# A change to a kernel

A Trainium2 kernel in Tile for eight cores. Each change is traced through the code before it is run; then its result is given, and at the end why.

## The inputs

From the reference program:

~~~python
D_MODEL = 1024
BATCH = 1
SEQ = 1024
DEPTH = 1
N_MLSTM_HEADS = 4
MLSTM_WIDTH = D_MODEL // 2
V_HEAD_DIM = MLSTM_WIDTH // N_MLSTM_HEADS
QK_HEAD_DIM = V_HEAD_DIM // 2
QK_WIDTH = N_MLSTM_HEADS * QK_HEAD_DIM
N_GATES = 4 * N_MLSTM_HEADS
CHUNK = 128
N_FOURIER_GROUPS = 4
FOURIER_WIDTH = D_MODEL - MLSTM_WIDTH
FOURIER_GROUP_DIM = FOURIER_WIDTH // N_FOURIER_GROUPS
MIX_WIDTH = MLSTM_WIDTH + FOURIER_WIDTH
IN_SPLITS = [QK_WIDTH, QK_WIDTH, MLSTM_WIDTH, MLSTM_WIDTH, FOURIER_WIDTH, N_GATES]
IN_COLS = sum(IN_SPLITS)
D_FF = 4 * D_MODEL
N_MOD = 6
ALPHA = (2 * DEPTH) ** 0.25
BETA = (8 * DEPTH) ** -0.25
LN_EPS = 1e-5
kernel_name = "hybrid_mlstm_fnet_deepnorm_adaln_block"
_first_inputs = setup_float32
_narrow_inputs = setup_float32
~~~

The reference program's inputs, by name, type and shape, before any split over the cores:

~~~text
x: bfloat16 [1, 1024, 1024]
c: bfloat16 [1, 1024]
w_ada: bfloat16 [1, 1024, 6144]
b_ada: bfloat16 [1, 6144]
w_in: bfloat16 [1, 1024, 2064]
b_gate: bfloat16 [1, 16]
mlstm_norm_w: bfloat16 [1, 512]
w_out: bfloat16 [1, 1024, 1024]
ln1_g: bfloat16 [1, 1024]
ln1_b: bfloat16 [1, 1024]
w_ff1: bfloat16 [1, 1024, 4096]
b_ff1: bfloat16 [1, 4096]
w_ff2: bfloat16 [1, 4096, 1024]
b_ff2: bfloat16 [1, 1024]
ln2_g: bfloat16 [1, 1024]
ln2_b: bfloat16 [1, 1024]
~~~

## The kernel

This version passes the check below. Parts that the changes do not touch are left out, as marked.

~~~python
import numpy as np
import ml_dtypes
import concourse.bass as bass
import concourse.tile as tile
from concourse import mybir
from concourse.libnrt import PhysicalAddress, get_dma_mask_from_physical, logical_to_physical_core_id
from concourse.kernels.custom_comms.operand import DstId, remote_transfer
F32 = mybir.dt.float32
BF = mybir.dt.bfloat16
ALU = mybir.AluOpType
ACT = mybir.ActivationFunctionType
AX = mybir.AxisListType
ALPHA = 2 ** 0.25
EPS = 1e-5
GROUP = [list(range(8))]
# ... lines 16 to 39 left out
def _send(cc, arm, dst_phys, src, dst, sem):
    pa = PhysicalAddress.from_phys(dst_phys)
    mask = get_dma_mask_from_physical(arm.pa.phys, dst_phys)
    cc.remote_dma_fused([remote_transfer(
        dst_ids=[DstId(rid=pa.rid, pnc=pa.pnc)], dma_engine_mask=mask,
        remote_sem=sem.sem, src=src, dst=dst)])
    return bin(mask).count("1")
def _swap(tc, cc, src, dst, sem):
    n = 0
    for arm in tc.SwitchCoreId([mybir.EngineType.Pool], n=128):
        n = _send(cc, arm, _peer(arm.pa.phys), src, dst, sem)
    trig = cc.last_trigger
    cc.wait_inc(sem, n, acquire=[dst])
    return trig
def _join(tc, cc, pairs, sem):
    n = 0
    for arm in tc.SwitchCoreId([mybir.EngineType.Pool], n=256):
        h = arm.logical % 2
        n = 0
        for src, dst in pairs:
            for phys in (_peer(arm.pa.phys), arm.pa.phys):
                n += _send(cc, arm, phys, src, dst(h), sem)
    cc.wait_inc(sem, n, acquire=[dst(h) for _, dst in pairs for h in (0, 1)])
def kernel(tc, ins, outs):
    nc = tc.nc
    V, S, G, T = nc.vector, nc.scalar, nc.gpsimd, nc.tensor
    x, c = ins["x"][0], ins["c"]
    w_ada, b_ada = ins["w_ada"][0], ins["b_ada"]
    w_in, w_out = ins["w_in"][0], ins["w_out"][0]
    w1, w2 = ins["w_ff1"][0], ins["w_ff2"][0]
# ... lines 70 to 89 left out
    def after(later, earlier):
        tc.add_manual_dep(later.ins, earlier.ins.name, mybir.DependencyInfo(
            mybir.DependencyClass.Sync, mybir.DependencyReason.DATA), reason="order")
    with tc.tile_pool(name="sb", bufs=1) as sb, \
            tc.tile_pool(name="ps", bufs=8, space=bass.MemoryType.PSUM) as pp, \
            tc.manual_schedule(engines={mybir.EngineType.PE, mybir.EngineType.DVE, mybir.EngineType.Activation}):
        def bank(shape=(128, 512), dt=F32):
            return pp.tile(list(shape), dt, name="bank", tag="b")
        def st(shape, dt, name):
            return sb.tile(list(shape), dt, name=name, tag=SHARE.get(name, name))
        S.preload_act_table_set("natural_log_exp_and_others")
        xs = st([128, 1024], BF, "xs")
        idt = st([128, 416], BF, "idt")
        cdw = st([64, 2, 2, 128], BF, "cdw")
        wo = st([128, 8, 512], BF, "wo")
        wout = st([128, 8, 1024], BF, "wout")
# ... lines 106 to 112 stand in the diff
        hr = st([128, 8, 64], BF, "hr")
        abr = st([64, 8, 256], BF, "abr")
        modA = st([128, 8, 2], F32, "modA")
        modB = st([128, 8, 4], F32, "modB")
        epst = st([128, 1], F32, "epst")
        V.memset(epst[:], EPS)
# ... lines 119 to 125 left out
        nc.scalar.dma_start(out=idt[:], in_=d_id[:, :])
        idb = idt[:, 0:128]
        badaA = st([1, 256], BF, "badaA")
        badaB = st([1, 512], BF, "badaB")
        bg16 = st([128, 16], BF, "bg16")
        nc.gpsimd.dma_start(out=badaA[:], in_=b_ada[:, bass.ds(pidg * 256, 256)])
        wadaA = w2t[:, 4:6, :].rearrange("p a (b c) -> p (a b) c", c=256)
        wadaB = w2t[:, 0:4, :].rearrange("p a (b c) -> p (a b) c", c=512)
        wsrc = w_ada.rearrange("(p k) n -> p k n", k=8)
        nc.sync.dma_start(out=wadaA[:], in_=wsrc[:, :, bass.ds(pid * 256, 256)])
        nc.gpsimd.dma_start(out=bg16[:], in_=ins["b_gate"][:, :].broadcast_to([128, 16]))
        win_k = w_in.rearrange("(k p) n -> p k n", p=128)
# ... lines 138 to 140 left out
        nc.sync.dma_start(out=w16[:], in_=win_k[:, :, 2048:2064])
        nc.sync.dma_start(out=wp[:, :, 0:64], in_=win_k[:, :, bass.ds(pid * 64 + 512, 64)])
        nc.sync.dma_start(out=wp[:, :, 64:128], in_=win_k[:, :, bass.ds(pid * 64 + 1536, 64)])
        nc.sync.dma_start(out=wp[:, :, 128:192], in_=win_k[:, :, bass.ds(head * 64, 64)])
        nc.sync.dma_start(out=wp[:, :, 192:256], in_=win_k[:, :, bass.ds(head * 64 + 256, 64)])
        nc.sync.dma_start(out=badaB[:], in_=b_ada[:, bass.ds(pid * 512 + 2048, 512)])
        dft = w2t[:, 12:16, :].rearrange("p a (b c) -> p a b c", c=512)
# ... lines 148 to 158 left out
        G.memset(Mx[:], 0.0)
        ab = st([64, 8, 2, 2, 64], BF, "ab")
        V.memset(ab[:, 0, 1, 0, 0:1], 0.0)
        V.memset(ab[:, 4, 1, 0, 0:1], 0.0)
        selE = st([128, 8, 128], BF, "selE")
        G.memset(selE[:], 0.0)
        G.tensor_copy(out=selE[0:64, :, 0:64], in_=idt[0:64, 384:392].unsqueeze(2).broadcast_to([64, 8, 64]))
        G.tensor_copy(out=selE[64:128, :, 64:128], in_=idt[64:128, 392:400].unsqueeze(2).broadcast_to([64, 8, 64]))
# ... lines 167 to 181 left out
        S.activation(out=ce[:], in_=cvec[:], func=ACT.Exp, scale=-1.0)
        mv, rs = ln_stats(xs, "lnx")
        V.tensor_scalar(out=ce[:], in0=ce[:], scalar1=1.0, scalar2=None, op0=ALU.add)
        V.reciprocal(out=ce[:], in_=ce[:])
        cact = st([128, 8], BF, "cact")
        V.tensor_tensor(out=cact[:], in0=ce[:], in1=cvec[:], op=ALU.mult)
        xn = st([128, 1024], BF, "xn")
        V.tensor_scalar(out=xn[:], in0=xs[:], scalar1=mv[:, 0:1], scalar2=rs[:], op0=ALU.subtract, op1=ALU.mult)
        def gemv(w, b, n, pm, ms):
            for m in ms:
                for k in range(8):
                    T.matmul(pm[:, m:m + 1], lhsT=w[:, k, m * 128:(m + 1) * 128], rhs=cact[:, k:k + 1], start=(k == 0), stop=False)
                T.matmul(pm[:, m:m + 1], lhsT=b[0:1, m * 128:(m + 1) * 128], rhs=one1[:, 0:1], start=False, stop=True)
# ... lines 195 to 197 left out
        V.tensor_copy(out=cf[:, 0:3], in_=idt[:, 0:384].rearrange("p (a b) -> p a b", a=3))
        bigm = st([128, 2, 128], BF, "bigm")
        V.tensor_scalar(out=bigm[:], in0=cf[:, 1:3], scalar1=-30000.0, scalar2=30000.0, op0=ALU.mult, op1=ALU.add)
# ... lines 201 to 212 left out
        V.tensor_copy(out=modm[:], in_=pm1[:])
        V.memset(cf[:, 3], 1.0)
        V.tensor_copy(out=cf[:, 4], in_=idt[:, 127::-1])
        idf, triF, triB, ones, flip = [cf[:, i, :] for i in range(5)]
        negm = st([64, 16], F32, "negm")
        V.tensor_copy(out=negm[:], in_=idt[0:64, 400:416])
        selM = st([128, 2, 8], F32, "selM")
        G.tensor_copy(out=selM[:, 0], in_=selE[:, :, 0])
        G.tensor_copy(out=selM[:, 1], in_=selE[:, :, 64])
        def mask(d):
# ... lines 223 to 234 left out
        with tc.collective(replica_groups=GROUP, shared_outs=[h_[:] for h_ in hall] + [modA[:], gall[:]], sems=6) as cc:
            def send_h(i):
                return cc.remote_dma_broadcast_einops(hall[i][:], hown[:, 2 * i:2 * i + 2].rearrange("p k s -> p (k s)"), remote_sem=cc.sems[2 + i], repeat="R p f -> S p R f")
            i0 = cc.remote_dma_broadcast_einops(modA[:], modm[:], remote_sem=cc.sems[0], repeat="R p f -> S p R f")
            ih = [send_h(0), send_h(1)]
            cc.wait_inc(cc.sems[0], i0, acquire=[modA[:]])
# ... lines 241 to 258 left out
            bqk = st([128, 3], F32, "bqk")
# ... lines 260 to 266 left out
            i3 = cc.remote_dma_broadcast_einops(gall[:], gown[:], remote_sem=cc.sems[1], repeat="R p f -> S p R f")
            trig_g = cc.last_trigger
            ih += [send_h(2), send_h(3)]
            for i in range(4):
                if i == 2:
                    cc.wait_inc(cc.sems[1], i3, acquire=[gall[:]])
                cc.wait_inc(cc.sems[2 + i], ih[i], acquire=[hall[i][:]])
        after(nc.sync.dma_start(out=dft[:], in_=d_t[:, :].rearrange("p (a b c) -> p a b c", a=4, b=2)), trig_g)
        wos = w_out.rearrange("(k p) n -> p k n", p=128)
        for k in range(8):
            G.tensor_scalar(out=hmo[:, k], in0=hown[:, k], scalar1=sc1[:, k:k + 1], scalar2=mA[:, k:k + 1], op0=ALU.mult, op1=ALU.add)
        vz = [bank((128, 4, 128)), bank((128, 4, 128))]
# ... lines 279 to 289 left out
        V.tensor_copy(out=gates[:].rearrange("p d g (c o) -> p c (d g) o", o=1),
                      in_=gall[:].rearrange("p c (g h) -> p c g h", h=4)[:, :, :, bass.ds(headv, 1)])
# ... lines 292 to 294 left out
        V.scalar_tensor_tensor(out=af[:], in0=fgate, scalar=-1.0, in1=fgate, op0=ALU.mult, op1=ALU.max)
        S.activation(out=af[:], in_=af[:], func=ACT.Exp, scale=-1.0)
        S.activation(out=af[:], in_=af[:], func=ACT.Ln, bias=1.0)
        lf = st([128, 2, 8], F32, "lf")
        V.scalar_tensor_tensor(out=lf[:], in0=fgate, scalar=0.0, in1=af[:], op0=ALU.min, op1=ALU.subtract)
        onesv = cf[:, 3, 0:7]
        V.tensor_tensor_scan(out=px[:, 0, 1:8], data0=onesv, data1=lf[:, 0, 0:7], initial=0.0, op0=ALU.mult, op1=ALU.add)
        V.tensor_tensor_scan(out=px[:, 1, 6::-1], data0=onesv, data1=lf[:, 1, 7:0:-1], initial=0.0, op0=ALU.mult, op1=ALU.add)
        Fp = bank((128, 2, 8))
        T.matmul(Fp[:], lhsT=ones, rhs=px[:], start=True, stop=False, skip_group_check=True)
        for d, tr in ((0, triF), (1, triB)):
            T.matmul(Fp[:, d, :], lhsT=tr, rhs=lf[:, d, :], start=False, stop=(d == 1), skip_group_check=True)
        proj(2)
        Fs = st([128, 2, 8], F32, "Fs")
        V.tensor_copy(out=Fs[:], in_=Fp[:])
        a4 = a2[:, 0:144].rearrange("p (d x) -> p d x", x=72)[:, :, 0:64].rearrange("p d (b e) -> p d b e", e=32)[:, :, :, 0:8]
        V.tensor_tensor(out=a4, in0=igate.unsqueeze(2).broadcast_to([128, 2, 2, 8]), in1=Fs[:].unsqueeze(2).broadcast_to([128, 2, 2, 8]), op=ALU.subtract)
        At = bank((64, 128))
# ... lines 313 to 319 left out
        S.activation(out=ko[:], in_=qk[64:128, :], func=ACT.Identity, bias=bqk[64:128, 0:1])
        S.activation(out=qo[:], in_=qk[0:64, :], func=ACT.Identity, bias=bqk[0:64, 1:2], scale=0.125)
        Ml = st([64, 128], F32, "Ml")
        V.tensor_tensor_scan(out=Ml[:], data0=At[:], data1=zer[:], initial=0.0, op0=ALU.max, op1=ALU.max)
        dg = st([16, 16], F32, "dg")
        V.tensor_scalar(out=dg[:], in0=idf[0:16, 0:16], scalar1=Ml[0:16, 127:128], scalar2=None, op0=ALU.mult)
        Xp = bank((64, 16))
        T.matmul(Xp[:], lhsT=ones[0:16, 0:64], rhs=dg[:], start=True, stop=True)
        V.tensor_tensor(out=xm[:, 0:16], in0=Xp[:], in1=negm[:], op=ALU.add)
        pmx = st([64, 1], F32, "pmx")
        V.tensor_reduce(out=pmx[:], in_=xm[:], axis=AX.X, op=ALU.max)
        dgp = st([16, 16], F32, "dgp")
        V.tensor_scalar(out=dgp[:], in0=idf[0:16, 0:16], scalar1=pmx[0:16], scalar2=None, op0=ALU.mult)
        Md = st([64, 128], F32, "Md")
        DD = st([128, 128], BF, "DD")
        V.tensor_scalar(out=Md[:], in0=Ml[:], scalar1=pmx[:], scalar2=pmx[:], op0=ALU.max, op1=ALU.subtract)
        V.tensor_copy(out=DD[0:64], in_=Md[:])
        V.tensor_tensor(out=DD[32:64], in0=Md[32:64], in1=DD[32:64], op=ALU.subtract)
        V.tensor_copy(out=DD[64:128], in_=DD[0:64, ::-1])
        proj(3, "v")
        proj(4, "v")
        pmb = bank((128, 16))
        T.matmul(pmb[:], lhsT=ones[0:16, :], rhs=dgp[:], start=True, stop=True)
        exb = st([128, 2, 8], F32, "exb")
        V.tensor_tensor(out=exb[:], in0=a4[:, :, 0, :], in1=pmb[:].rearrange("p (d c) -> p d c", d=2), op=ALU.subtract)
# ... lines 345 to 347 left out
        with tc.collective(replica_groups=GROUP, shared_outs=[qT[:], kT[:]], sems=1, alternate_barrier_sems=True) as cc:
            _join(tc, cc, [(ko[:], lambda h: kT[:, 512 * h:512 * h + 512]),
                                  (qo[:], lambda h: qT[0:64, 512 * h:512 * h + 512]),
                                  (qo[:], lambda h: qT[64:128, 512 * h:512 * h + 512])], cc.sems[0])
        S.copy(out=Atc[:], in_=At[:])
        nA = st([64, 128], F32, "nA")
        LA = st([128, 128], BF, "LA")
        qev = S.activation(out=nA[:], in_=Atc[:], func=ACT.Identity, bias=pmx[:], scale=-1.0)
        S.activation(out=LA[0:64], in_=Atc[:], func=ACT.Identity, bias=pmx[:], scale=-1.0)
        for d_ in (
# ... lines 358 to 364 stand in the diff
        V.tensor_scalar(out=dg2[:, 0], in0=idf[0:16, 0:16], scalar1=Mx[0:16, 127:128], scalar2=None, op0=ALU.mult)
        V.tensor_scalar(out=dg2[:, 1], in0=idf[0:16, 0:16], scalar1=Md[0:16, 127:128], scalar2=-1.0, op0=ALU.mult, op1=ALU.mult)
        V.tensor_copy(out=Mx[64:96], in_=Mx[0:32, ::-1])
        P = st([128, 2, 8, 128], BF, "P")
        eS = st([128, 1024], BF, "eS")
        qS = st([128, 1024], BF, "qS")
        def build_P(hf, d, full=False):
            Mb = masks.pop((hf, d)) if (hf, d) in masks else mask(d)
            if full:
                T.matmul(Mb[:], lhsT=LA[:], rhs=selE[:, 4 * hf:4 * hf + 4, 64 * d:64 * d + 1].broadcast_to([128, 4, 128]), start=False, stop=False, skip_group_check=True)
            for q in range(4):
                T.matmul(Mb[:, q, :], lhsT=selE[:, 4 * hf + q, 64 * d:64 * d + 1].broadcast_to([128, 128]), rhs=DD[:], start=False, stop=(q == 3), skip_group_check=True)
            if full:
                S.activation(out=P[:, d, 4 * hf:4 * hf + 4], in_=Mb[:], func=ACT.Exp, scale=-1.0)
            else:
                for q in range(4):
                    S.activation(out=P[:, d, 4 * hf + q], in_=Mb[:, q], func=ACT.Exp, scale=-1.0, bias=exb[:, d, 4 * hf + q:4 * hf + q + 1])
        def build_eS(hf):
            eb = bank((128, 4, 128))
            for q in range(4):
                T.matmul(eb[:, q, :], lhsT=selE[:, 4 * hf + q, :], rhs=DD[:], start=True, stop=True)
            S.activation(out=eS[:, 512 * hf:512 * hf + 512], in_=eb[:].rearrange("p a b -> p (a b)"), func=ACT.Exp, scale=-1.0)
        proj(6, "v")
        build_P(0, 0)
        V.tensor_tensor(out=LA[32:64], in0=nA[32:64], in1=LA[32:64], op=ALU.subtract)
        V.tensor_copy(out=LA[64:128], in_=LA[0:64, ::-1])
        xp = bank((128, 3, 16))
        T.matmul(xp[:, 0:2, :], lhsT=ones[0:16, :], rhs=dg2[:], start=True, stop=True)
        T.matmul(xp[:, 2, :], lhsT=Mx[:], rhs=selM[:].rearrange("p d c -> p (d c)"), start=True, stop=True)
        proj(7, "v")
        ex = st([128, 3, 16], F32, "ex")
        V.tensor_tensor(out=ex[:, 0].rearrange("p (d c) -> p d c", d=2), in0=a4[:, :, 0, :], in1=xp[:, 0, :].rearrange("p (d c) -> p d c", d=2), op=ALU.subtract)
# ... lines 397 to 411 stand in the diff
        G.tensor_tensor(out=zp[:, 1], in0=zs[:, 0:4], in1=zs[:, 4:8], op=ALU.subtract)
        with tc.collective(replica_groups=GROUP, shared_outs=[abr[:], hr[:], modB[:]], sems=3) as cc:
            kp = bank((128, 8, 64), BF)
            for ch in range(8):
                T.transpose(kp[:, ch, :], kT[:, ch * 128:(ch + 1) * 128], idb[0:64, 0:64])
            ks = st([128, 8, 64], BF, "ks")
            V.tensor_copy(out=ks[:], in_=kp[:])
            wv = st([128, 8, 2, 65], BF, "wv")
            for d in range(2):
                V.tensor_tensor(out=wv[:, :, d, :], in0=vaug[:], in1=exs[:, 0, d, :].unsqueeze(2).broadcast_to([128, 8, 65]), op=ALU.mult)
# ... lines 422 to 424 left out
            for hf in range(2):
                sp = bank((128, 4, 128))
                for q in range(4):
                    cs = slice((4 * hf + q) * 128, (4 * hf + q) * 128 + 128)
                    T.matmul(sp[:, q, :], lhsT=kT[:, cs], rhs=qT[0:64, cs], start=True, stop=True)
# ... lines 430 to 459 stand in the diff
            modb = st([128, 32], BF, "modb")
            g1b = st([128, 1024], BF, "g1b")
            g2b = st([128, 1024], BF, "g2b")
            def mod_row(dst, n0):
                for hf in range(2):
                    gb = bank((128, 4, 128))
                    for q in range(4):
                        n = n0 + 4 * hf + q
                        T.matmul(gb[:, q, :], lhsT=modb[:, n:n + 1].broadcast_to([128, 128]), rhs=idb, start=True, stop=True)
                    S.activation(out=dst[:, 512 * hf:512 * hf + 512], in_=gb[:].rearrange("p a b -> p (a b)"), func=ACT.Identity, bias=1.0)
            def weigh(hf, d, eng):
                eng.tensor_tensor(out=Sw[:, d, 4 * hf:4 * hf + 4], in0=Ssb[:, 4 * hf:4 * hf + 4], in1=P[:, d, 4 * hf:4 * hf + 4], op=ALU.mult)
            weigh(0, 0, V)
            V.tensor_copy(out=C[:, 0], in_=kv[:, 0])
            for i in range(1, 7):
                V.scalar_tensor_tensor(out=C[:, i], in0=C[:, i - 1], scalar=dec[:, i:i + 1], in1=kv[:, i], op0=ALU.mult, op1=ALU.add)
                if i == 3:
                    V.tensor_tensor(out=qS[:], in0=qT[:], in1=eS[:], op=ALU.mult)
                    V.tensor_copy(out=Cb[:, 0:4], in_=C[:, 0:4])
# ... lines 479 to 507 stand in the diff
            def num(pairs):
                nb = [bank((128, 4, 65)) for _ in pairs]
                for q in range(4):
                    for (hf, d), b_ in zip(pairs, nb):
# ... lines 512 to 519 left out
            def div(nm):
                for hf in range(2):
                    sl = slice(4 * hf, 4 * hf + 4)
                    for d in range(2):
                        dp = nm[hf, d][:, :, 64:65]
                        V.scalar_tensor_tensor(out=den[:, sl, d:d + 1], in0=dp, scalar=-1.0, in1=flv[:, sl, d:d + 1], op0=ALU.mult, op1=ALU.max)
                for hf in range(2):
                    sl = slice(4 * hf, 4 * hf + 4)
                    for d in range(2):
                        V.tensor_tensor(out=den[:, sl, d:d + 1], in0=nm[hf, d][:, :, 64:65], in1=den[:, sl, d:d + 1], op=ALU.max)
                V.reciprocal(out=den[:], in_=den[:])
                for hf in range(2):
                    sl = slice(4 * hf, 4 * hf + 4)
                    for d in range(2):
                        V.tensor_tensor(out=hd[:, sl, d], in0=nm[hf, d][:, :, 0:64], in1=den[:, sl, d].unsqueeze(2).broadcast_to([128, 4, 64]), op=ALU.mult)
                return V.tensor_tensor(out=hs_[:], in0=hd[:, :, 0], in1=hd[:, :, 1], op=ALU.add)
            def scale_wout(k, eng):
# ... lines 537 to 576 stand in the diff
            for j in range(2):
# ... lines 578 to 588 stand in the diff
        hrs = st([128, 4], F32, "hrs")
        yn = st([128, 4, 128], BF, "yn")
        for h in range(4):
            V.bn_stats(out=hst[:, h], in_=hrv[:, h])
        for h in range(4):
            V.bn_aggr(out=hmv[:, h], in_=hst[:, h])
        S.activation(out=hrs[:].unsqueeze(2), in_=hmv[:, :, 1:2], func=ACT.Ln, bias=epst[:])
        S.activation(out=hrs[:], in_=hrs[:], func=ACT.Exp, scale=-0.5)
        gate = st([128, 512], BF, "gate")
        V.tensor_tensor(out=gate[:], in0=sg[:], in1=rows["mlstm_norm_w"][:], op=ALU.mult)
        scale_wout(0, V)
        hnb = st([128, 4], F32, "hnb")
        V.scalar_tensor_tensor(out=hnb[:].unsqueeze(2), in0=hmv[:, :, 0:1], scalar=-1.0, in1=hrs[:].unsqueeze(2), op0=ALU.mult, op1=ALU.mult)
        for h in range(4):
            if h < 2:
# ... lines 604 to 609 stand in the diff
        for h in range(4):
# ... lines 611 to 617 stand in the diff
                self.s, self.q, self.c = st([128, 2], F32, name + "_s"), st([128, 2], F32, name + "_q"), st([128, 6], F32, name + "_c")
                self.junk = st([128, 512], BF, name + "_j")
                self.mean, self.rs = self.c[:, 1:2], self.c[:, 5:6]
            def half(self, hf, src):
# ... lines 622 to 624 left out
                else:
                    V.tensor_scalar(out=self.mean, in0=self.s[:, 0:1], scalar1=self.s[:, 1:2], scalar2=1.0 / 1024, op0=ALU.add, op1=ALU.mult)
                S.activation(out=self.junk[:], in_=src, func=ACT.Square, scale=1.0 / 32, bias=c[:, 0:1], accum_out=self.q[:, hf:hf + 1])
            def shift(self):
                c = self.c
                V.scalar_tensor_tensor(out=c[:, 2:3], in0=c[:, 0:1], scalar=32.0, in1=self.mean, op0=ALU.mult, op1=ALU.add)
                V.tensor_scalar(out=c[:, 3:4], in0=c[:, 2:3], scalar1=c[:, 2:3], scalar2=None, op0=ALU.mult)
            def finish(self):
                c = self.c
                V.tensor_scalar(out=c[:, 4:5], in0=self.q[:, 0:1], scalar1=self.q[:, 1:2], scalar2=c[:, 3:4], op0=ALU.add, op1=ALU.subtract)
                S.activation(out=self.rs, in_=c[:, 4:5], func=ACT.Ln, bias=epst[:])
                S.activation(out=self.rs, in_=self.rs, func=ACT.Exp, scale=-0.5)
        sa, sb_ = Stats("sa"), Stats("sc")
        for hf in range(2):
            hs = slice(512 * hf, 512 * hf + 512)
            for k in (0, 1, 2, 3):
# ... lines 641 to 663 stand in the diff
        V.tensor_scalar(out=h2[:], in0=x1[:], scalar1=sb_.mean, scalar2=sb_.rs, op0=ALU.subtract, op1=ALU.mult)
        h2T = st([128, 8, 128], BF, "h2T")
        via_v = (0, 2, 4, 6, 7)
        tps = [bank((128, 5, 128), BF), bank((128, 3, 128), BF)]
# ... lines 668 to 670 left out
        for k in range(8):
            src = tps[slot[k][0]][:, slot[k][1], :]
            if k in via_v:
                h2_done = V.tensor_scalar(out=h2T[:, k], in0=src, scalar1=sc2[:, k:k + 1], scalar2=sh2[:, k:k + 1], op0=ALU.mult, op1=ALU.add)
            else:
                S.activation(out=h2T[:, k], in_=src, func=ACT.Identity, scale=sc2[:, k:k + 1], bias=sh2[:, k:k + 1])
        h2P = st([128, 8, 128], BF, "h2P")
        with tc.collective(replica_groups=GROUP, shared_outs=[h2P[:]], sems=1, alternate_barrier_sems=True) as cc:
            _swap(tc, cc, h2T[:].rearrange("p k s -> p (k s)"), h2P[:].rearrange("p k s -> p (k s)"), cc.sems[0])
        after(nc.sync.dma_start(out=rows["b_ff2"][:], in_=ins["b_ff2"][:, :].broadcast_to([128, 1024])), h2_done)
        for i in range(4):
            after(nc.sync.dma_start(out=w2t[:, 4 * i:4 * i + 4], in_=w2s[:, 4 * i:4 * i + 4]), h2_done)
# ... lines 683 to 688 stand in the diff
            for k in ks_:
                eng.tensor_tensor(out=w2t[:, k], in0=w2t[:, k], in1=g2b[:], op=ALU.mult)
        def ff1(hsrc, name, act, per_group):
# ... lines 692 to 701 stand in the diff
                        S.activation(out=r[:, qq], in_=fb[:, q], func=ACT.Relu, bias=b1f[:, qq:qq + 1])
                    else:
                        V.tensor_scalar(out=r[:, qq], in0=fb[:, q], scalar1=b1f[:, qq:qq + 1], scalar2=0.0, op0=ALU.add, op1=ALU.max)
                V.tensor_tensor(out=r[:, 4 * q4:4 * q4 + 4], in0=r[:, 4 * q4:4 * q4 + 4], in1=r[:, 4 * q4:4 * q4 + 4], op=ALU.mult)
                per_group(q4)
            return r
        scale_w2((3, 7, 11, 15), G)
        vk = [k for k in range(16) if k % 4 != 3]
        fo = ff1(h2T, "fo", (0, 2), lambda q: scale_w2(vk[2 * q - 2:2 * q], V) if q else None)
        fq = ff1(h2P, "fq", (1, 3), lambda q: scale_w2(vk[6 + 2 * q:8 + 2 * q], V))
        pm = st([128, 3, 128], F32, "pm")
        for h in range(2):
# ... lines 714 to 802 stand in the diff
~~~

## The check

Each version is built for the chip and then run in the instruction-level simulator with its race detector on. The run must end, and the outputs must be finite and agree with the reference within bounds. A version can fail by a data race, a semaphore race, a deadlock, NaN or inf, wrong values, a read of memory that it has not written, or a refusal by the build. The simulator fills memory that was never written with NaN and refuses most reads of bytes that still belong to an earlier tile. Tile gives a tile its slot at its first write; tiles of one tag take their slots in the order in which the code first writes them, while other ready work may be reordered; a deadlock over slots is found when the kernel is built.

## Change 1, to the kernel above

~~~diff
--- before.py
+++ after.py
@@ -106,7 +106,7 @@
         w1t = st([128, 8, 2048], BF, "w1t")
         w2t = st([128, 16, 1024], BF, "w2t")
         rows = {}
-        for nm, n in (("mlstm_norm_w", 512), ("ln1_g", 1024), ("ln1_b", 1024), ("ln2_g", 512), ("ln2_b", 512), ("b_ff2", 1024)):
+        for nm, n in (("mlstm_norm_w", 512), ("ln1_g", 1024), ("ln1_b", 1024), ("ln2_g", 512), ("ln2_b", 512), ("ln2_gq", 256), ("ln2_bq", 256), ("b_ff2", 1024)):
             rows[nm] = st([128, n], BF, "r_" + nm)
         b1r = st([16, 128], BF, "b1r")
         hmo = st([128, 8, 128], BF, "hmo")
@@ -358,7 +358,9 @@
                 nc.sync.dma_start(out=wadaB[:], in_=wsrc[:, :, bass.ds(pid * 512 + 2048, 512)]),
                 nc.sync.dma_start(out=cdw[:], in_=d_cd[:, :].rearrange("p (a b c) -> p a b c", a=2, b=2)),
                 nc.sync.dma_start(out=wout[:, 4:8], in_=wos[:, 4:8]),
-                nc.sync.dma_start(out=wo[:, 0:4], in_=win_k[:, 0:4, 1024:1536])):
+                nc.sync.dma_start(out=wo[:, 0:4], in_=win_k[:, 0:4, 1024:1536]),
+                nc.sync.dma_start(out=wo[:, 4:8], in_=win_k[:, 4:8, 1024:1536]),
+                nc.sync.dma_start(out=rows["mlstm_norm_w"][:], in_=ins["mlstm_norm_w"][:, :].broadcast_to([128, 512]))):
             after(d_, qev)
         V.tensor_scalar(out=Mx[0:32], in0=Ml[0:32], scalar1=pmx[0:32], scalar2=None, op0=ALU.max)
         dg2 = st([16, 2, 16], F32, "dg2")
@@ -397,15 +399,15 @@
         V.tensor_copy(out=ex[:, 1], in_=xp[:, 1])
         V.scalar_tensor_tensor(out=ex[:, 2], in0=Fs[:].rearrange("p d c -> p (d c)"), scalar=-1.0, in1=xp[:, 2], op0=ALU.mult, op1=ALU.subtract)
         S.activation(out=ex[:], in_=ex[:], func=ACT.Exp)
-        zs = st([128, 8, 64], BF, "zs")
-        for g in range(2):
-            S.copy(out=zs[:, 4 * g:4 * g + 4], in_=vz[g][:, :, 64:128])
         exs = ex[:].rearrange("p w (d c) -> p w d c", d=2)
         build_P(1, 1)
         zp = st([128, 2, 4, 64], BF, "zp")
         for g in range(2):
             sl = slice(4 * g, 4 * g + 4)
             V.tensor_tensor(out=vaug[:, sl, 0:64], in0=vz[g][:, :, 0:64], in1=browB[:].unsqueeze(1).broadcast_to([128, 4, 64]), op=ALU.add)
+        zs = st([128, 8, 64], BF, "zs")
+        for g in range(2):
+            S.copy(out=zs[:, 4 * g:4 * g + 4], in_=vz[g][:, :, 64:128])
         dec = st([128, 7], F32, "dec")
         flv = exs[:, 2].rearrange("p d c -> p c d")
         G.tensor_tensor(out=zp[:, 0], in0=zs[:, 0:4], in1=zs[:, 4:8], op=ALU.add)
@@ -430,30 +432,30 @@
                 S.copy(out=Ssb[:, 4 * hf:4 * hf + 4], in_=sp[:])
             build_eS(0)
             build_eS(1)
+            kv = bank((128, 7, 65))
+            for i in range(7):
+                T.matmul(kv[0:64, i, :], lhsT=ks[:, i, :], rhs=wv[:, i, 0, :], start=True, stop=True)
+                T.matmul(kv[64:128, i, :], lhsT=ks[:, 7 - i, :], rhs=wv[:, 7 - i, 1, :], start=True, stop=True)
             bz = bank((64, 1))
             for k in range(8):
                 T.matmul(bz[:], lhsT=wp[:, k, 64:128], rhs=shb[:, k:k + 1], start=(k == 0), stop=(k == 7))
             S.mul(out=bqk[0:64, 2:3], in_=bz[:], mul=32.0)
-            pm2 = bank((128, 4))
             build_P(0, 1, True)
-            kv = bank((128, 7, 65))
-            for i in range(7):
-                T.matmul(kv[0:64, i, :], lhsT=ks[:, i, :], rhs=wv[:, i, 0, :], start=True, stop=True)
-                T.matmul(kv[64:128, i, :], lhsT=ks[:, 7 - i, :], rhs=wv[:, 7 - i, 1, :], start=True, stop=True)
             eo = [bank(), bank()]
             Es, Os = eo[0][0:64], eo[1][64:128]
             for k in range(4):
                 for i, o in enumerate((Es, Os)):
                     T.matmul(o, lhsT=zp[:, i, k, :], rhs=dft[:, k, i, :], start=(k == 0), stop=(k == 3))
+            def v4(ap):
+                return ap.rearrange("p (r t) -> p r t", t=64)
+            S.copy(out=ab[:, 0:4, 0, 0, :], in_=v4(Es[:, 0:256]))
+            S.copy(out=ab[:, 4:8, 0, 0, :], in_=v4(Es[:, 256:0:-1]))
+            S.activation(out=ab[:, 0, 0, 0, 0:1], in_=Es[:, 0:1], func=ACT.Identity, bias=bqk[0:64, 2:3])
+            S.copy(out=ab[:, 0, 1, 0, 1:64], in_=Es[:, 257:320])
+            S.copy(out=ab[:, 1:4, 1, 0, :], in_=v4(Es[:, 320:512]))
+            S.mul(out=ab[:, 4, 1, 0, 1:64], in_=Es[:, 511:448:-1], mul=-1.0)
+            S.mul(out=ab[:, 5:8, 1, 0, :], in_=v4(Es[:, 448:256:-1]), mul=-1.0)
             build_P(1, 0, True)
-            gemv(wadaB, badaB, 4, pm2, (0, 1, 2, 3))
-            modm2 = st([128, 4], F32, "modm2")
-            mev = S.copy(out=modm2[:], in_=pm2[:])
-            i3 = cc.remote_dma_broadcast_einops(modB[:], modm2[:], remote_sem=cc.sems[2], repeat="R p f -> S p R f")
-            for d_ in (
-                    nc.sync.dma_start(out=wo[:, 4:8], in_=win_k[:, 4:8, 1024:1536]),
-                    nc.sync.dma_start(out=rows["mlstm_norm_w"][:], in_=ins["mlstm_norm_w"][:, :].broadcast_to([128, 512]))):
-                after(d_, mev)
             C = st([128, 7, 65], F32, "C")
             Cb = st([128, 7, 65], BF, "Cb")
             Sw = st([128, 2, 8, 128], BF, "Sw")
@@ -479,29 +481,14 @@
                     weigh(1, 1, V)
             V.tensor_copy(out=Cb[:, 4:7], in_=C[:, 4:7])
             weigh(0, 1, V)
-            weigh(1, 0, G)
-            def v4(ap):
-                return ap.rearrange("p (r t) -> p r t", t=64)
-            S.copy(out=ab[:, 0:4, 0, 0, :], in_=v4(Es[:, 0:256]))
-            S.copy(out=ab[:, 4:8, 0, 0, :], in_=v4(Es[:, 256:0:-1]))
-            S.activation(out=ab[:, 0, 0, 0, 0:1], in_=Es[:, 0:1], func=ACT.Identity, bias=bqk[0:64, 2:3])
-            S.copy(out=ab[:, 0, 1, 0, 1:64], in_=Es[:, 257:320])
-            S.copy(out=ab[:, 1:4, 1, 0, :], in_=v4(Es[:, 320:512]))
-            S.mul(out=ab[:, 4, 1, 0, 1:64], in_=Es[:, 511:448:-1], mul=-1.0)
-            S.mul(out=ab[:, 5:8, 1, 0, :], in_=v4(Es[:, 448:256:-1]), mul=-1.0)
+            weigh(1, 0, V)
             V.tensor_copy(out=ab[:, 0:4, 0, 1, :], in_=v4(Os[:, 0:256]))
             V.tensor_copy(out=ab[:, 4:8, 0, 1, :], in_=v4(Os[:, 255::-1]))
-            V.tensor_copy(out=ab[:, 0:4, 1, 1, :], in_=v4(Os[:, 256:512]))
-            ab_done = V.tensor_scalar(out=ab[:, 4:8, 1, 1, :], in0=v4(Os[:, 511:255:-1]), scalar1=-1.0, scalar2=None, op0=ALU.mult)
-            def gate_o():
-                op_ = bank()
-                for k in range(8):
+            S.copy(out=ab[:, 0:4, 1, 1, :], in_=v4(Os[:, 256:512]))
+            S.mul(out=ab[:, 4:8, 1, 1, :], in_=v4(Os[:, 511:255:-1]), mul=-1.0)
+            def gate_o(op_, ks_):
+                for k in ks_:
                     T.matmul(op_[:], lhsT=hmo[:, k, :], rhs=wo[:, k, :], start=(k == 0), stop=(k == 7))
-                sg = st([128, 512], F32, "sg")
-                S.activation(out=sg[:], in_=op_[:], func=ACT.Exp, scale=-1.0)
-                S.activation(out=sg[:], in_=sg[:], func=ACT.Ln, bias=1.0)
-                S.activation(out=sg[:], in_=sg[:], func=ACT.Exp, scale=-1.0)
-                return sg
             hd = st([128, 8, 2, 64], BF, "hd")
             hs_ = st([128, 8, 64], BF, "hs_")
             den = st([128, 8, 2], F32, "den")
@@ -537,40 +524,50 @@
                 return eng.tensor_tensor(out=wout[:, k], in0=wout[:, k], in1=g1b[:], op=ALU.mult)
             i1 = cc.remote_dma_broadcast_einops(abr[:], ab[:].rearrange("p r a w t -> p r (a w t)"), remote_sem=cc.sems[0], rearrange="R P S F -> S P R F")
             trig_ab = cc.last_trigger
-            for d_ in (
-                    nc.sync.dma_start(out=wout[:, 0:2], in_=wos[:, 0:2]),
-                    nc.sync.dma_start(out=rows["ln1_g"][:], in_=ins["ln1_g"][:, :].broadcast_to([128, 1024])),
-                    nc.sync.dma_start(out=b1r[:], in_=ins["b_ff1"][0].rearrange("(k p) -> k p", p=128))):
-                after(d_, ab_done)
             nm = {}
             for ps in ([(0, 0), (1, 1)], [(0, 1), (1, 0)]):
                 for p_, b_ in zip(ps, num(ps)):
                     nm[p_] = b_
+            pm2 = bank((128, 4))
+            gemv(wadaB, badaB, 4, pm2, (0, 1, 2, 3))
+            modm2 = st([128, 4], F32, "modm2")
+            mev = S.copy(out=modm2[:], in_=pm2[:])
+            i3 = cc.remote_dma_broadcast_einops(modB[:], modm2[:], remote_sem=cc.sems[2], repeat="R p f -> S p R f")
+            hs_done = div(nm)
             cc.wait_inc(cc.sems[2], i3, acquire=[modB[:]])
             mB = modB[:].rearrange("p r m -> p (r m)")
-            V.tensor_copy(out=modb[:], in_=mB)
+            S.copy(out=modb[:], in_=mB)
+            op_ = bank()
+            gate_o(op_, range(0, 4))
             mod_row(g1b, 0)
-            hs_done = div(nm)
+            gate_o(op_, range(4, 8))
+            eg = st([128, 512], F32, "eg")
+            S.activation(out=eg[:], in_=op_[:], func=ACT.Exp, scale=-1.0)
             cc.wait_inc(cc.sems[0], i1, acquire=[abr[:]])
             i2 = cc.remote_dma_broadcast_einops(hr[:], hs_[:], remote_sem=cc.sems[1], rearrange="R P S F -> S P R F")
             trig_h = cc.last_trigger
             for k in (4, 5):
                 scale_wout(k, V)
-            for k in (7, 6):
+            for k in (7, 6, 3):
                 after(scale_wout(k, G), hs_done)
+            V.tensor_scalar(out=eg[:], in0=eg[:], scalar1=1e18, scalar2=None, op0=ALU.min)
             cc.wait_inc(cc.sems[1], i2, acquire=[hr[:]])
-        after(nc.sync.dma_start(out=wout[:, 2:4], in_=wos[:, 2:4]), hs_done)
-        after(nc.sync.dma_start(out=rows["ln1_b"][:], in_=ins["ln1_b"][:, :].broadcast_to([128, 1024])), hs_done)
+        for d_ in (
+                nc.sync.dma_start(out=wout[:, 0:2], in_=wos[:, 0:2]),
+                nc.sync.dma_start(out=wout[:, 2:4], in_=wos[:, 2:4]),
+                nc.sync.dma_start(out=b1r[:], in_=ins["b_ff1"][0].rearrange("(k p) -> k p", p=128)),
+                nc.sync.dma_start(out=rows["ln1_g"][:], in_=ins["ln1_g"][:, :].broadcast_to([128, 1024])),
+                nc.sync.dma_start(out=rows["ln1_b"][:], in_=ins["ln1_b"][:, :].broadcast_to([128, 1024]))):
+            after(d_, hs_done)
         w1s = w1.rearrange("(k p) n -> p k n", p=128)
         w2s = w2.rearrange("(k p) n -> p k n", p=128)
         for i in range(4):
-            d_ = nc.sync.dma_start(out=w1t[:, 2 * i:2 * i + 2], in_=w1s[:, 2 * i:2 * i + 2])
+            d_ = nc.sync.dma_start(out=w1t[:, :, 512 * i:512 * i + 512], in_=w1s[:, :, 512 * i:512 * i + 512])
             after(d_, hs_done)
         sh2 = mB[:, 8:16]
         sc2 = st([128, 8], F32, "sc2")
         V.tensor_scalar(out=sc2[:], in0=mB[:, 16:24], scalar1=1.0, scalar2=None, op0=ALU.add)
         yT = st([128, 8, 128], BF, "yT")
-        sg = gate_o()
         fp = bank((128, 4, 64, 2))
         abr4 = abr[:].rearrange("p (g j) (a w t) -> p g j a t w", j=2, a=2, w=2)
         for g in range(4):
@@ -578,11 +575,17 @@
                 for q in range(2):
                     T.matmul(fp[:, g], lhsT=cdw[:, j, q, :], rhs=abr4[:, g, j, q], start=(j == 0 and q == 0), stop=(j == 1 and q == 1))
         S.copy(out=yT[:, 4:8], in_=fp[:].rearrange("p g t w -> p g (t w)"))
+        sg = eg
+        S.activation(out=sg[:], in_=sg[:], func=ACT.Ln, bias=1.0)
+        S.activation(out=sg[:], in_=sg[:], func=ACT.Exp, scale=-1.0)
         mx = [bank(), bank()]
         for k in (4, 5, 6, 7):
             for hf in range(2):
                 hs = slice(512 * hf, 512 * hf + 512)
                 T.matmul(mx[hf][:], lhsT=yT[:, k, :], rhs=wout[:, k, hs], start=(k == 4), stop=False)
+        b1p = bank((128, 16), BF)
+        T.transpose(b1p[:], b1r[:], idt[0:16, 0:16])
+        b1f = st([128, 16], F32, "b1f")
         hrv = hr[:].rearrange("p (h j) e -> p h (j e)", j=2)
         hst = st([128, 4, 6], F32, "hst")
         hmv = st([128, 4, 2], F32, "hmv")
@@ -604,6 +607,8 @@
                 V.tensor_scalar(out=yn[:, h], in0=hrv[:, h], scalar1=hmv[:, h, 0:1], scalar2=hrs[:, h:h + 1], op0=ALU.subtract, op1=ALU.mult)
             else:
                 S.activation(out=yn[:, h], in_=hrv[:, h], func=ACT.Identity, scale=hrs[:, h:h + 1], bias=hnb[:, h:h + 1])
+        mod_row(g2b, 24)
+        S.copy(out=b1f[:], in_=b1p[:])
         scale_wout(1, V)
         V.tensor_tensor(out=yn[:], in0=yn[:], in1=gate[:].rearrange("p (h e) -> p h e", h=4), op=ALU.mult)
         yp = bank((128, 4, 128), BF)
@@ -611,7 +616,6 @@
             T.transpose(yp[:, h, :], yn[:, h, :], idb)
         V.tensor_copy(out=yT[:, 0:4], in_=yp[:])
         scale_wout(2, V)
-        scale_wout(3, V)
         x1p = st([128, 1024], F32, "x1p")
         class Stats:
             def __init__(self, name):
@@ -641,23 +645,18 @@
                 T.matmul(mx[hf][:], lhsT=yT[:, k, :], rhs=wout[:, k, hs], start=False, stop=(k == 3))
             V.scalar_tensor_tensor(out=x1p[:, hs], in0=xs[:, hs], scalar=ALPHA, in1=mx[hf][:], op0=ALU.mult, op1=ALU.add, accum_out=sa.s[:, hf:hf + 1])
             sa.half(hf, x1p[:, hs])
-        b1p = bank((128, 16), BF)
-        T.transpose(b1p[:], b1r[:], idt[0:16, 0:16])
-        b1f = st([128, 16], F32, "b1f")
-        mod_row(g2b, 24)
         warm(24)
         x1 = st([128, 1024], BF, "x1")
         t1 = st([128, 1024], F32, "ln1_t")
         H = [slice(0, 512), slice(512, 1024)]
-        sa.shift()
         for hf in range(2):
             V.scalar_tensor_tensor(out=t1[:, H[hf]], in0=x1p[:, H[hf]], scalar=sa.mean, in1=rows["ln1_g"][:, H[hf]], op0=ALU.subtract, op1=ALU.mult)
             if hf == 0:
+                sa.shift()
                 sa.finish()
         for hf in range(2):
             V.scalar_tensor_tensor(out=x1[:, H[hf]], in0=t1[:, H[hf]], scalar=sa.rs, in1=rows["ln1_b"][:, H[hf]], op0=ALU.mult, op1=ALU.add, accum_out=sb_.s[:, hf:hf + 1])
             sb_.half(hf, x1[:, H[hf]])
-        S.copy(out=b1f[:], in_=b1p[:])
         sb_.shift()
         sb_.finish()
         h2 = st([128, 1024], BF, "h2")
@@ -683,6 +682,8 @@
         for nm in ("ln2_g", "ln2_b"):
             for h in range(2):
                 after(nc.sync.dma_start(out=rows[nm][64 * h:64 * h + 64], in_=ins[nm][:, 512 * h:512 * h + 512].broadcast_to([64, 512])), h2_done)
+            for h in range(4):
+                after(nc.sync.dma_start(out=rows[nm + "q"][32 * h:32 * h + 32], in_=ins[nm][:, 256 * h:256 * h + 256].broadcast_to([32, 256])), h2_done)
         rr = st([128, 1024], F32, "rr")
         G.tensor_tensor(out=rr[:], in0=g2b[:], in1=rows["b_ff2"][:], op=ALU.mult)
         def scale_w2(ks_, eng):
@@ -692,10 +693,10 @@
             r = st([128, 16, 128], BF, name)
             for q4 in range(4):
                 fb = bank((128, 4, 128))
-                for q in range(4):
+                for q, k in ([(q, k) for k in range(8) for q in range(4)] if q4 == 0 else [(q, k) for q in range(4) for k in range(8)]):
                     qq = 4 * q4 + q
-                    for k in range(8):
-                        T.matmul(fb[:, q, :], lhsT=w1t[:, k, qq * 128:qq * 128 + 128], rhs=hsrc[:, k, :], start=(k == 0), stop=(k == 7))
+                    st_ = (k == 0 and q == 0) if q4 == 0 else (k == 0)
+                    T.matmul(fb[:, q, :], lhsT=w1t[:, k, qq * 128:qq * 128 + 128], rhs=hsrc[:, k, :], start=st_, stop=(k == 7), skip_group_check=(q4 == 0))
                 for q in range(4):
                     qq = 4 * q4 + q
                     if q4 in act:
@@ -714,89 +715,132 @@
             V.tensor_tensor(out=pm[:, 0, 64 * h:64 * h + 64], in0=idf[:, 0:64], in1=idf[:, 64:128], op=ALU.add)
         V.tensor_scalar(out=pm[:, 1], in0=pm[:, 0], scalar1=-16.0, scalar2=None, op0=ALU.mult)
         V.scalar_tensor_tensor(out=pm[:, 2], in0=idf, scalar=32.0, in1=pm[:, 1], op0=ALU.mult, op1=ALU.add)
+        qm = st([128, 128], F32, "qm")
+        V.tensor_tensor(out=qm[:, 0:32], in0=pm[:, 0, 0:32], in1=pm[:, 0, 32:64], op=ALU.add)
+        for h in range(1, 4):
+            V.tensor_copy(out=qm[:, 32 * h:32 * h + 32], in_=qm[:, 0:32])
         rx = st([128, 2, 512], F32, "rx")
-        for t in range(2):
-            for h in range(2):
-                ts, hs = slice(64 * t, 64 * t + 64), slice(512 * h, 512 * h + 512)
-                V.scalar_tensor_tensor(out=rx[64 * h:64 * h + 64, t], in0=x1[ts, hs], scalar=ALPHA, in1=rr[ts, hs], op0=ALU.mult, op1=ALU.add)
-        def ff2(r, t, between=None):
-            yb = bank()
+        def fill_rx(r0, n, out_):
+            w = 8 * n
+            for h in range(128 // n):
+                V.scalar_tensor_tensor(out=out_[n * h:n * h + n], in0=x1[r0:r0 + n, w * h:w * h + w], scalar=ALPHA, in1=rr[r0:r0 + n, w * h:w * h + w], op0=ALU.mult, op1=ALU.add)
+        fill_rx(0, 64, rx[:, 0])
+        def ff2(r, r0, n, yb, step=None):
+            w = 8 * n
             for k in range(16):
-                for h in range(2):
-                    T.matmul(yb[64 * h:64 * h + 64], lhsT=r[:, k, 64 * t:64 * t + 64], rhs=w2t[:, k, 512 * h:512 * h + 512], start=(k == 0), stop=(k == 15))
-                if between is not None:
-                    between(k)
-            return yb
+                for h in range(128 // n):
+                    T.matmul(yb[n * h:n * h + n], lhsT=r[:, k, r0:r0 + n], rhs=w2t[:, k, w * h:w * h + w], start=(k == 0), stop=(k == 15))
+                if step is not None:
+                    step(k)
         snd = st([128, 2, 512], BF, "snd")
         rcv = st([128, 2, 512], BF, "rcv")
         yy = st([128, 2, 512], F32, "yy")
         fin = st([128, 2, 512], BF, "fin")
-        lc = st([128, 2, 8], F32, "lc")
+        lc = st([128, 3, 8], F32, "lc")
         junk = st([128, 512], BF, "fjunk")
         tf = st([128, 2, 512], F32, "tf")
         class Last:
-            def __init__(self, t, yb):
-                self.t, self.c = t, lc[:, t]
+            def __init__(self, t):
+                self.n = 64 if t == 0 else 32
+                self.w = 8 * self.n
+                cs = slice(0, 512) if t == 0 else slice(256 * t - 256, 256 * t)
+                self.yy, self.rx, self.tf, self.fin = [a[:, min(t, 1), cs] for a in (yy, rx, tf, fin)]
+                self.c = lc[:, t]
+                self.g, self.b = [rows[nm + ("" if t == 0 else "q")] for nm in ("ln2_g", "ln2_b")]
+                self.m = pm[:, 0, :] if t == 0 else qm[:]
+            def rows(self, yb):
                 c = self.c
-                V.scalar_tensor_tensor(out=yy[:, t], in0=yb[:], scalar=1.0, in1=rx[:, t], op0=ALU.mult, op1=ALU.add, accum_out=c[:, 0:1])
-                V.tensor_scalar(out=c[:, 1:2], in0=c[:, 0:1], scalar1=-1.0 / (512 * 32), scalar2=None, op0=ALU.mult)
-                S.activation(out=junk[:], in_=yy[:, t], func=ACT.Square, scale=1.0 / 32, bias=c[:, 1:2], accum_out=c[:, 2:3])
+                V.scalar_tensor_tensor(out=self.yy, in0=yb, scalar=1.0, in1=self.rx, op0=ALU.mult, op1=ALU.add, accum_out=c[:, 0:1])
+                V.tensor_scalar(out=c[:, 1:2], in0=c[:, 0:1], scalar1=-1.0 / (self.w * 32), scalar2=None, op0=ALU.mult)
+                S.activation(out=junk[:, 0:self.w], in_=self.yy, func=ACT.Square, scale=1.0 / 32, bias=c[:, 1:2], accum_out=c[:, 2:3])
             def means(self):
                 c = self.c
-                mp = bank((128, 2))
-                for i in range(2):
-                    T.matmul(mp[:, i:i + 1], lhsT=pm[:, 1 + i, :], rhs=c[:, 1:2], start=True, stop=True)
-                V.tensor_copy(out=c[:, 3:5], in_=mp[:])
-                V.tensor_scalar(out=c[:, 5:6], in0=c[:, 4:5], scalar1=c[:, 4:5], scalar2=EPS, op0=ALU.mult, op1=ALU.add)
-                V.scalar_tensor_tensor(out=tf[:, self.t], in0=yy[:, self.t], scalar=c[:, 3:4], in1=rows["ln2_g"][:], op0=ALU.subtract, op1=ALU.mult)
+                mp = bank((128, 1))
+                T.matmul(mp[:], lhsT=self.m, rhs=c[:, 0:1], start=True, stop=True)
+                V.tensor_scalar(out=c[:, 3:4], in0=mp[:], scalar1=1.0 / 1024, scalar2=None, op0=ALU.mult)
+                V.scalar_tensor_tensor(out=c[:, 4:5], in0=c[:, 0:1], scalar=1.0 / self.w, in1=c[:, 3:4], op0=ALU.mult, op1=ALU.subtract)
+                V.tensor_scalar(out=c[:, 5:6], in0=c[:, 4:5], scalar1=c[:, 4:5], scalar2=self.w / 1024.0, op0=ALU.mult, op1=ALU.mult)
+                V.scalar_tensor_tensor(out=self.tf, in0=self.yy, scalar=c[:, 3:4], in1=self.g[:], op0=ALU.subtract, op1=ALU.mult)
             def finish(self):
-                c, t = self.c, self.t
+                c = self.c
                 vp = bank((128, 1))
-                T.matmul(vp[:], lhsT=pm[:, 0, :], rhs=c[:, 2:3], start=True, stop=True)
-                S.activation(out=c[:, 6:7], in_=vp[:], func=ACT.Ln, bias=c[:, 5:6])
+                for n, i in enumerate((5, 2)):
+                    T.matmul(vp[:], lhsT=self.m, rhs=c[:, i:i + 1], start=(n == 0), stop=(n == 1))
+                S.activation(out=c[:, 6:7], in_=vp[:], func=ACT.Ln, bias=epst[:])
                 S.activation(out=c[:, 7:8], in_=c[:, 6:7], func=ACT.Exp, scale=-0.5)
-                V.scalar_tensor_tensor(out=fin[:, t], in0=tf[:, t], scalar=c[:, 7:8], in1=rows["ln2_b"][:], op0=ALU.mult, op1=ALU.add)
-        fall = w1t[:, 0:4, :].rearrange("p a (b t c) -> p (a b) t c", t=2, c=512)
-        outv = out.rearrange("(r t p) (h c) -> t h p r c", t=2, p=64, h=2)
-        def store(engs, t, r0, r1, src):
-            for h, eng in enumerate(engs):
-                eng.dma_start(out=outv[t][h, :, r0:r1, :], in_=src[64 * h:64 * h + 64])
-        def collect(t):
-            with tc.collective(replica_groups=GROUP, shared_outs=[fall[:, :, t]], sems=7, alternate_barrier_sems=True) as cc:
-                for arm in tc.SwitchCoreId([mybir.EngineType.Pool], n=256):
-                    rank = arm.logical % 8
-                    base = arm.logical - rank
-                    def phys(r):
-                        return logical_to_physical_core_id(base + r, arm.node_id_4 & 1, trn_type="TRN2")
-                    if rank:
-                        _send(cc, arm, phys(0), fin[:, t], fall[:, rank, t], cc.sems[rank - 1])
-                    else:
-                        cc.wait_entry_barrier(synchronizes=[])
-                        for r in range(1, 8):
-                            n = bin(get_dma_mask_from_physical(phys(r), phys(0))).count("1")
-                            cc.wait_inc(cc.sems[r - 1], n, acquire=[fall[:, r, t]])
-        def step(k):
-            if k == 4:
-                la.means()
-            if k == 8:
-                la.finish()
-        with tc.collective(replica_groups=GROUP, shared_outs=[rcv[:]], sems=2, alternate_barrier_sems=True) as cc:
-            S.copy(out=snd[:, 0], in_=ff2(fq, 0)[:])
+                V.scalar_tensor_tensor(out=self.fin, in0=self.tf, scalar=c[:, 7:8], in1=self.b[:], op0=ALU.mult, op1=ALU.add)
+        la, lb, lc_ = [Last(t) for t in range(3)]
+        fA = w1t[:, 0:2, :].rearrange("p a (b c) -> p (a b) c", c=1024)
+        fB, fC = [w1t[:, i, :].rearrange("p (b c) -> p b c", c=1024) for i in (2, 3)]
+        outv = out.rearrange("(r t) c -> t r c", t=128)
+        def arms(tc_, n=256):
+            for arm in tc_.SwitchCoreId([mybir.EngineType.Pool], n=n):
+                rank = arm.logical % 8
+                base = arm.logical - rank
+                yield arm, rank, (lambda r, base=base, arm=arm: logical_to_physical_core_id(base + r, arm.node_id_4 & 1, trn_type="TRN2"))
+        def bits(phys, r):
+            return bin(get_dma_mask_from_physical(phys(r), phys(0))).count("1")
+        with tc.collective(replica_groups=GROUP, shared_outs=[rcv[:], fA[:], fB[:], fC[:]], sems=8, alternate_barrier_sems=True) as cc:
+            def collect(last, dst, sems):
+                n, w = last.n, last.w
+                per = 128 // n
+                for arm, rank, phys in arms(tc):
+                    mask = get_dma_mask_from_physical(arm.pa.phys, phys(0))
+                    on = [i for i in range(16) if mask >> i & 1]
+                    pa = PhysicalAddress.from_phys(phys(0))
+                    p0 = n * (rank % per)
+                    cc.remote_dma_fused([remote_transfer(
+                        dst_ids=[DstId(rid=pa.rid, pnc=pa.pnc)], dma_engine_mask=sum(1 << i for i in on[h::per]), remote_sem=sems[rank // 4].sem,
+                        src=last.fin[n * h:n * h + n], dst=dst[p0:p0 + n, rank // per, w * h:w * h + w]) for h in range(per)])
+            def receive(last, dst, sems):
+                per = 128 // last.n
+                for arm, rank, phys in arms(tc):
+                    if rank == 0:
+                        for g in range(2):
+                            m = 4 // per
+                            cc.wait_inc(sems[g], sum(bits(phys, r) for r in range(4 * g, 4 * g + 4)), acquire=[dst[:, m * g:m * g + m]])
+            def step(k):
+                if k == 8:
+                    la.means()
+                if k == 15:
+                    la.finish()
+            ya = bank()
+            ff2(fq, 0, 64, ya)
+            S.copy(out=snd[:, 0], in_=ya[:])
             _swap(tc, cc, snd[:, 0], rcv[:, 0], cc.sems[0])
             V.tensor_tensor(out=rx[:, 0], in0=rx[:, 0], in1=rcv[:, 0], op=ALU.add)
-            la = Last(0, ff2(fo, 0))
-            yb = ff2(fq, 1, step)
-            S.copy(out=snd[:, 1], in_=yb[:])
+            ya = bank()
+            ff2(fo, 0, 64, ya)
+            la.rows(ya[:])
+            yq = bank((128, 2, 256))
+            ff2(fq, 64, 32, yq[:, 0], step)
+            fill_rx(64, 32, rx[:, 1, 0:256])
+            ff2(fq, 96, 32, yq[:, 1])
+            fill_rx(96, 32, rx[:, 1, 256:512])
+            S.copy(out=snd[:, 1], in_=yq[:].rearrange("p a b -> p (a b)"))
+            collect(la, fA, cc.sems[2:4])
             _swap(tc, cc, snd[:, 1], rcv[:, 1], cc.sems[1])
-        store((nc.sync, nc.sync), 0, 0, 1, fin[:, 0:1])
-        collect(0)
-        V.tensor_tensor(out=rx[:, 1], in0=rx[:, 1], in1=rcv[:, 1], op=ALU.add)
-        lb = Last(1, ff2(fo, 1))
-        lb.means()
-        lb.finish()
-        for r0, r1 in ((1, 4), (4, 8)):
-            store((nc.sync, nc.sync), 0, r0, r1, fall[:, r0:r1, 0])
-        store((nc.sync, nc.scalar), 1, 0, 1, fin[:, 1:2])
-        collect(1)
-        for r0, r1 in ((1, 4), (4, 6), (6, 8)):
-            store((nc.sync, nc.scalar), 1, r0, r1, fall[:, r0:r1, 1])
+            for t, l_ in ((0, lb), (1, lc_)):
+                V.tensor_tensor(out=l_.rx, in0=l_.rx, in1=rcv[:, 1, 256 * t:256 * t + 256], op=ALU.add)
+            receive(la, fA, cc.sems[2:4])
+            yb = [bank((128, 256)), bank((128, 256))]
+            ff2(fo, 64, 32, yb[0])
+            def step_b(k):
+                if k == 8:
+                    lb.means()
+                if k == 14:
+                    lb.finish()
+            lb.rows(yb[0][:])
+            ff2(fo, 96, 32, yb[1], step_b)
+            collect(lb, fB, cc.sems[4:6])
+            receive(lb, fB, cc.sems[4:6])
+            lc_.rows(yb[1][:])
+            lc_.means()
+            lc_.finish()
+            collect(lc_, fC, cc.sems[6:8])
+            receive(lc_, fC, cc.sems[6:8])
+        for g in range(4):
+            nc.sync.dma_start(out=outv[0:64, 2 * g:2 * g + 2].rearrange("t r c -> r t c"), in_=fA[:, g])
+        for r0, f in ((64, fB), (96, fC)):
+            for g in range(2):
+                (nc.sync, nc.scalar)[g].dma_start(out=outv[r0:r0 + 32, 4 * g:4 * g + 4].rearrange("t r c -> r t c"), in_=f[:, g])
~~~

### Trace

1. Hunks in order.
 - `rows` gains `ln2_gq` and `ln2_bq`, `[128,256]` BF each.
 - The `qev` list gains the loads of `wo[:, 4:8]` and `mlstm_norm_w`.
 - `zs` moves below `build_P(1, 1)` and the `vaug` adds.
 - `kv` moves before `bz`, the `Es` copies move up, and `pm2`, `gemv` and `modB`'s send leave.
 - `weigh(1, 0)` goes from G to V, two `Os` copies go to ScalarE, and `gate_o` takes a bank and a range.
 - In the collective, `gemv` and the `modB` send follow `num`, the new tile `eg` appears, and G scales `k in (7, 6, 3)`. The loads of `wout[:, 0:2]`, `wout[:, 2:4]`, `b1r`, `ln1_g` and `ln1_b` now follow the block. `w1t` loads by columns.
 - `sg = eg`; `b1p`, `b1f` and `mod_row(g2b, 24)` move up.
 - `scale_wout(3, V)` is removed.
 - `sa.shift()` moves after the first `t1` write.
 - Quarter rows are loaded; `ff1`'s first group runs k outermost.
 - The tail uses one collective with 8 semaphores, `qm`, the new `Last`, `collect`, `receive` and new output DMAs.

2. The `qev` list. `wo[:, 4:8]` and the norm row used to wait for `mev`; now they wait for `qev`. Their readers, `gate_o(op_, range(4, 8))` and `gate`, are written later, so the reads depend on the loads. What shares `wo`'s slot is in the `SHARE` table, left out. Within the printed lines the change is only earlier traffic.

3. `zs` and `vaug`. `vz[g][:, :, 0:64]` goes to V, then `vz[g][:, :, 64:128]` to ScalarE. They share a bank; Tile serializes two engines on one bank. `zp[:, 0]` on G reads `zs`, whose writers stand above it. This order closes.

4. PSUM slots around `kv`. The order is now kv, bz, mask, eo0, eo1, mask, four `num` banks, pm2, op_, two `gb`. With eight slots, is a slot awaited that only later work frees? `kv` is freed by the V loop over `C`, which needs `wv`, `ks` and `qS`, all from earlier PE work. `eo[0]` is freed by ScalarE copies standing before `build_P(1, 0, True)`. `eo[1]` is freed by two V copies and two ScalarE copies, none needing `num`. The four `nm` banks fall free in `div`, which stands before `op_` and `mod_row(g1b, 0)`; `pm2`, which precedes `div`, can take the slot of `kv` or a mask. No cycle appears in the printed part.

5. `ab` on two engines. `ab[:, 0:4, 1, 1, :]` and `ab[:, 4:8, 1, 1, :]` are now ScalarE outputs, fp32 PSUM to BF SBUF, legal for ScalarE. The removed `ab_done` gated only DMAs that now wait on `hs_done`. The `i1` send reads `ab` after all writers in program order.

6. Gate arithmetic. `eg = exp(-x)`, clamped at 1e18 on V, then `ln(1+eg)` and `exp(-...)`. The clamp is written before the Ln, and all act on one tile, so the result is the sigmoid.

7. `scale_wout` over k. Its line is `out=wout[:, k], in0=wout[:, k], in1=g1b[:]`. Each k needs its load traced before it.
 - k = 4, 5 on V and 7, 6 on G: `wout[:, 4:8]` is loaded in the `qev` list, long before.
 - k = 0: the V call stands after the block; the load of `wout[:, 0:2]` follows the collective, and so stands above it.
 - k = 1 and 2: V calls near `yn` and `yT`, below both loads.
 - k = 3: `for k in (7, 6, 3): after(scale_wout(k, G), hs_done)` stands inside the collective. The load `nc.sync.dma_start(out=wout[:, 2:4], in_=wos[:, 2:4])` stands after the collective's end.

8. Can the k = 3 read still follow the load? Tile derives dependencies from the order in which accesses are traced. The G instruction reads `wout[:, 3]` first, so the later DMA to `wout[:, 2:4]` becomes a write after that read. `after(d_, hs_done)` adds an edge from `hs_done` to the DMA, and the G scale has the same edge; neither puts the DMA before the scale. Rescheduling Pool work cannot invert that hazard.

9. Could another line have filled `wout[:, 3]` earlier? The printed loads of `wout` are `4:8`, `0:2` and `2:4`. Before the change, the `2:4` load preceded `scale_wout(3, V)`, and the diff only moves it within the same region; no earlier load of column 3 is printed. So the 1024 elements per partition at k = 3 are unwritten by this tile when G reads them. Either they are NaN fill or they belong to an earlier tile on that slot, depending on the `SHARE` table.

10. What follows if the read were tolerated? The DMA then replaces the product with raw `w_out`, and the deleted `scale_wout(3, V)` no longer scales it. `T.matmul(mx[hf][:], lhsT=yT[:, k, :], rhs=wout[:, k, hs], ...)` at k = 3 would use an unscaled block: head 3 without its `g1` gate. That is a second, later consequence.

11. `ff1` with k outermost. `fb` is 4 × 128 × 4 = 2048 bytes, one bank. `st_` is true only at k = 0, q = 0. The Trainium skill's PSUM page says `first_mm` clears the bits of the whole bank over the quadrants written, and that a later matmul overwrites where bits are clear. So q = 1..3 at k = 0 overwrite, and k = 1..7 add. M = 128 covers all quadrants. This is sound.

12. `Last` numbers. For t = 0, `c2` is the sum of (y - local mean)²/1024, and `c5` is (local mean - mean)² · 512/1024. `vp` adds both over the two partners, which is the variance. For t = 1, 2, w = 256 and `qm` is 1 where p ≡ j mod 32, filled by the add and three copies. The biases are consistent.

13. Tail transfers. For n = 64, rank 5: p0 = 64, slot 2, two pieces of 512 columns. For n = 32, rank 5: p0 = 32, slot 1, four pieces of 256. Destinations are disjoint. Each receive waits for the sum over ranks 0–3 or 4–7, matching `rank // 4` and the split of `on[h::per]`. Whether every mask holds at least four bits is decided in `get_dma_mask_from_physical`, whose code is not printed. Output DMAs pair `(2, 64, 1024)` for `fA`, and `(4, 32, 1024)` for `fB` and `fC`, with `(128, 1024)`; element counts agree, and the builder's treatment is not printed.

14. Ranking. The read of `wout[:, 3]` before its load is certain on every schedule and comes well before the tail. NaN or a wrong head would be its downstream forms. The forecast is a read of memory not yet written, at the G scale of k = 3.

Verdict before the run: it reads memory that it has not written, or goes out of bounds (chance of passing: 4 in 100).

### Result

The version read memory that it had not written, or went out of bounds.

~~~text
concourse.bass_interp.WorkerFailure: Worker process crashed during simulation: 1 (exit code 1), 2 (exit code 1), 3 (exit code 1), 4 (exit code 1), 5 (exit code 1), 6 (exit code 1), 7 (exit code 1), 8 (exit code 1)
Worker 1 raised RuntimeError: Attempt to read data for sbuf tensor wout_115 (id: 10) accessed memory that's uninitialized
(The other workers' errors are in this exception's `raised`, and on stderr.)
~~~

## Trying a fix

Steps 7 to 9 found this: the RuntimeError from worker 1 names tensor `wout_115`, the tile whose third block G scales before its load. The repair must trace that scale after the `2:4` load; moving only this call keeps the scaling on G and the loads behind `hs_done`.

~~~diff
--- before.py
+++ after.py
@@ -549,5 +549,5 @@
             for k in (4, 5):
                 scale_wout(k, V)
-            for k in (7, 6, 3):
+            for k in (7, 6):
                 after(scale_wout(k, G), hs_done)
             V.tensor_scalar(out=eg[:], in0=eg[:], scalar1=1e18, scalar2=None, op0=ALU.min)
@@ -560,4 +560,5 @@
                 nc.sync.dma_start(out=rows["ln1_b"][:], in_=ins["ln1_b"][:, :].broadcast_to([128, 1024]))):
             after(d_, hs_done)
+        after(scale_wout(3, G), hs_done)
         w1s = w1.rearrange("(k p) n -> p k n", p=128)
         w2s = w2.rearrange("(k p) n -> p k n", p=128)
~~~

The G scale now depends on the load of `wout[:, 2:4]`, and the `mx` matmuls at k = 3 read its product. No tile or semaphore is added, and the load needs nothing from later Pool work, so no cycle appears. The first fault stopped the run before the tail, so its engine masks, counts and transfers remain unproved. Their printed arithmetic agrees, which makes a pass more likely than a second fault. Chance of passing: 68 in 100.

The patched version passed the check.

The pass confirms that tracing the scale after the load cures the fault. The patched version was not run on a chip. The try's "third block" is index 3, the fourth block of `wout`. The second `hs_done` edge, on the scale, is redundant, since the load waits for `hs_done` already. Given up is the k = 3 scale's place inside the collective; G still does it. The other hunks passed only together.

## Why change 1 failed

Dependencies follow the order in which accesses are traced, and `scale_wout` reads its own output, so a scale must be written below the load of its slice. Before the change, `scale_wout(3, V)` stood after the `2:4` load; that place protected the read.

A chip would be harmed too: the load would land after the scale, by the code's own order, and `mx` would use block 3 of `wout` without the `g1b` factor (not run).

The trace in hindsight. The forecast was right. Steps 7 to 9 decided it, and they hold. The message says "uninitialized", which fits the first branch of step 9's open choice, memory never written, rather than another tile's bytes. Step 4 is wrong on one point: the V loop over `C` does not need `qS` but writes it, from `qT` and `eS`; the forecast does not rest on this. Step 10's consequence was not run.

Steps 2 and 9 touched the left-out `SHARE` table, and step 13 left the mask's bit count to unseen code and the output DMAs' pairing to the builder. The patched version keeps the tail's transfers and output DMAs unchanged, and it passed the check.

To carry over. When an in-place operation is moved earlier, or its index is added to an earlier loop, find the load that covers that slice and check that it is written above the new place; making two instructions follow the same third one does not by itself order them with each other.
